# A change to a kernel

A Trainium2 kernel in raw Bass. Each change is traced through the code before it is run; then its result is given, and at the end why.

## The inputs

From the reference program:

~~~python
D_MODEL = 1024
BATCH = 1
SEQ = 256
DEPTH = 2
HEAD_DIM = 64
A_HEADS = 8
A_KV_HEADS = 2
B_GROUPS = ((128, 1), (512, 4), (2048, 16))
B_HEADS_PER_GROUP = 4
B_HEADS = len(B_GROUPS) * B_HEADS_PER_GROUP
GRID_W = 64
ROPE_THETA = 10000.0
Q_BLOCK = 128
N_EXPERTS = 16
N_GROUPS = 4
EXPERTS_PER_GROUP = N_EXPERTS // N_GROUPS
TOP_K = 2
D_EXPERT = 256
LN_EPS = 1e-5
RMS_EPS = 1e-6
DN_ALPHA = (2.0 * DEPTH) ** 0.25
DN_BETA = (8.0 * DEPTH) ** -0.25
A_Q = A_HEADS * HEAD_DIM
A_KV = A_KV_HEADS * HEAD_DIM
B_W = B_HEADS * HEAD_DIM
B_OUT = B_HEADS_PER_GROUP * HEAD_DIM
N_IN = A_Q + 2 * A_KV + 3 * B_W + 2 * D_MODEL
IN_SPLITS = (A_Q, A_Q + A_KV, A_Q + 2 * A_KV, A_Q + 2 * A_KV + B_W,
             A_Q + 2 * A_KV + 2 * B_W, A_Q + 2 * A_KV + 3 * B_W)
CHUNK = 64
N_A_LAYERS = max(1, DEPTH // 2)
N_B_LAYERS = DEPTH - N_A_LAYERS
GLA_HEADS = 4
GLA_DK = D_MODEL // 2 // GLA_HEADS
GLA_DV = D_MODEL // GLA_HEADS
GLA_GATE_RANK = 16
GLA_GATE_TAU = 16.0
DIFF_HEADS = 8
def setup_inputs(seed=0):
    out = dict(first_inputs(seed))
    for name, value in second_inputs(seed + 1).items():
        if name != "x":
            out[name + "_2"] = value
    return out
def setup_inputs(seed=0):
    import zlib
    import numpy as np
    out = dict(_drawn_inputs(seed))
    spreads = {}
    factors = {'b_ada': 3.032,
     'q_norm_g': 8.0,
     'k_norm_g': 8.0,
     'a_b_gate_2': 4.058,
     'a_g_norm_2': 7.878,
     'b_lam_k1_2': 2.88,
     'b_lam_q2_2': 64.0,
     'b_lam_k2_2': 200.0,
     'b_g_sub_2': 22.014,
     'moe_b_group_2': 7.162,
     'moe_b_router_2': 8.0}
    for name, (base, spread) in spreads.items():
        noise = np.random.default_rng([zlib.crc32(name.encode()), seed]).standard_normal(out[name].shape)
        drawn = base * np.exp(spread * noise) if base else spread * noise
        out[name] = jnp.asarray(drawn.astype(out[name].dtype))
    for name, factor in factors.items():
        out[name] = (out[name] * factor).astype(out[name].dtype)
    return out
~~~

## The kernel

This version passes the check below. Parts that the changes do not touch are left out, as marked.

~~~python
import math
from contextlib import ExitStack
import numpy as np
import concourse.bass as bass
from concourse import mybir
F32 = mybir.dt.float32
F32R = mybir.dt.float32r
I32 = mybir.dt.int32
ALU = mybir.AluOpType
ACT = mybir.ActivationFunctionType
AX = mybir.AxisListType.X
P = 128
T = 256
TT = T // P
D = 1024
KD = D // P
DEPTH = 2
HD = 64
A_HEADS, A_KV = 8, 2
B_GROUPS = ((128, 1), (512, 4), (2048, 16))
NG, BH = len(B_GROUPS), 4
B_HEADS = NG * BH
NE = 16
F_1, F_2 = 256, 512
CHUNK = 64
GH, GDK, GDV = 4, 128, 256
LR = 16
DH = 8
DDV = 128
BUCKETS, MAX_DIST = 32, 128
ALPHA = (2.0 * DEPTH) ** 0.25
SCALE = HD ** -0.5
LAMBDA_INIT = 0.8 - 0.6 * math.exp(-0.3)
BIG = 1e30
FAR = 1e33
TINY = 1.1754944e-38
# ... lines 37 to 43 stand in the diff
CAP = P // 2
PAIRS = NE // 2
MOE_SLOTS_1 = NE * 3 // 2
MOE_SLOTS_2 = NE * 3
ADA_FIRST = [(0, n) for n in range(4)]
ADA_IN_MIXER = [[(0, n) for n in range(4, 10)] + [(1, n) for n in range(4)] + [(0, 10), (0, 11)],
                [(1, n) for n in range(4, ADA_SLOTS)]]
ADA_BEHIND_IN = [[0, 1, 1, 2, 2, 3, 4], [0, 1, 2, 3, 4]]
ADA_SUMMED_AFTER_IN = [[1, 2, 2, 3, 3, 4, 5], [1, 2, 3, 4, 5]]
ADA_AROUND_ROPE = [((1, 2), (3, 4), (5, 6)), ((1, 2), (3,), (4,))]
ATTENTION_SLOTS = [
    (("ada", 0), ("gate", 0), ("ada", 1), ("gate", 1), ("ada", 2), ("gate", 2), ("ada", 3), ("gate", 3), ("ada", 4)),
    (("ada", 0), ("gate", 0), ("ada", 1), ("gate", 1), ("ada", 2), ("gate", 2), ("gate", 3))]
ADA_AT_STEP = [3, 1]
ADA_BY_DVE = [1, 0]
ADA_LATE = [10, 11]
SLOTS = {}
N_SLOTS = 0
for _name, _n in (
    [("ada_first", len(ADA_FIRST))]
    + [(f"{w}{l}", n) for l in range(DEPTH) for w, n in
     (("in", IN_SLOTS + len(ADA_BEHIND_IN[l])), *((f"{what}{i}_", 1) for what, i in ATTENTION_SLOTS[l]),
      ("pa", 1), ("pb", 1), ("out", 2), ("moe", MOE_SLOTS_1))]
    + [("gla_in", 6), ("gla_out", 2), ("moe2", MOE_SLOTS_2), ("v", 1), ("kvq", 1), ("kvq_rest", 3), ("v_rest", 1), ("diff_out", 2), ("moe3", MOE_SLOTS_2)]
):
    SLOTS[_name] = N_SLOTS
    N_SLOTS += _n
CONST = {}
N_CONST = 0
for _name, _n in (("ident", P), ("eps_ln", 1), ("eps_rms", 1), ("one", 1), ("cos", TT * 32), ("sin", TT * 32),
                  ("later", P), ("before", P), ("place", CAP), ("in_chunk", 2), ("visible", 3 * P),
                  ("partition", 1), ("behind", 16), ("fold", 32), ("bucket", W), ("dist0", TT * T), ("dist1", T), ("dist2", T),
                  ("spare", W)):
    CONST[_name] = (N_CONST, _n)
    N_CONST += _n
VECS = {}
N_VECS = 0
for _name, _n in (("qn0", HD), ("qn1", HD), ("kn0", HD), ("kn1", HD), ("router_bias", NE),
                  ("lq1", HD), ("lk1", HD), ("lq2", HD), ("lk2", HD), ("b_group0", 4),
                  ("b_router0", NE), ("b_group1", 4), ("b_router1", NE)):
    VECS[_name] = (N_VECS, _n)
    N_VECS += _n
N_EARLY_VECS = VECS["b_group0"][0]
COLS = {}
N_COLS = 0
for _name, _n in (("c", KD), ("router", KD * 32), *((f"mix{l}", 2 * KD) for l in range(DEPTH)),
                  *((f"b_ada{l}", 6 * KD) for l in range(DEPTH)), ("route0", KD * 32), ("route1", KD * 32), ("lr", KD * LR), ("g_sub", 1), ("g_norm", KD),
                  *((f"norm{i}", 2 * KD) for i in range(4))):
    COLS[_name] = (N_COLS, _n)
    N_COLS += _n
N_EARLY_COLS = COLS["route0"][0]
ROWS = {}
N_ROWS = 0
for _name, _n in (("ada0", W), ("ada1", W), ("gate2", W), ("b_gate", W), ("rel", DH)):
    ROWS[_name] = (N_ROWS, _n)
    N_ROWS += _n
def in_slot(l, b):
    return SLOTS[f"in{l}"] + b + sum(x < b for x in ADA_BEHIND_IN[l])
def ada_slot(l, i):
    b = ADA_BEHIND_IN[l][i]
    return in_slot(l, b) + 1 + i - ADA_BEHIND_IN[l].index(b)
def ada_index(l, i):
    return len(ADA_BEHIND_IN[l]) + i
def ada_before(l):
    return len(ADA_FIRST) + sum(len(ADA_IN_MIXER[i]) for i in range(l))
def alibi_slope(h):
    return 2.0 ** (-8.0 * (h + 1) / B_HEADS)
MOE_NAMES = ("moe0", "moe1", "moe2", "moe3")
def pair_slots(fc):
    return fc + fc // 2
class Counts:
    def __init__(self):
        self.own, self.others = {}, {}
    def made(self, sem):
# ... lines 118 to 130 left out
OPEN = {RING: ((SLOTS["moe0"] + 2, SLOTS["in1"]), (SLOTS["moe1"] + 2, N_SLOTS)),
        RING + 1: ((SLOTS["moe0"] + 2, SLOTS["in1"]), (SLOTS["moe1"] + 2, SLOTS["gla_in"]),
                   (SLOTS["moe2"] + 4, SLOTS["v"]), (SLOTS["moe3"] + 4, N_SLOTS)),
        RING + 2: ((SLOTS["gla_in"] + 3, N_SLOTS),),
        RING + 3: ((0, SLOTS["ada0_0"]),),
        RING + 4: ((SLOTS["gla_out"], N_SLOTS),)}
BANKS = RING + len(OPEN)
def ring_order():
    banks, rounds, last = [], [], [-RING + b for b in range(RING)] + [None] * len(OPEN)
    for s in range(N_SLOTS):
        for b, spans in OPEN.items():
            inside = any(first <= s < end for first, end in spans)
            if inside and last[b] is None:
                last[b] = -N_SLOTS
# ... lines 145 to 148 left out
        last[b] = s
# ... lines 150 to 154 left out
    for first, end in OPEN.get(b, ()):
# ... lines 156 to 160 left out
def build(nc, x, consts, vecs, cols, rows, ln_vecs, stream, rel_rows, out):
    with ExitStack() as ctx:
# ... lines 163 to 169 left out
        ring = [sb(f"ring{i}", SLOT) for i in range(RING)]
        x_sb, ln_sb = (sb(n, 2 * D) for n in ("x_sb", "ln_sb"))
        (xn_sb, xn_r), (ht_sb, ht_r), (mt_sb, mt_r) = (sb_twin(n, 2 * D) for n in ("xn_sb", "ht_sb", "mt_sb"))
# ... lines 173 to 266 left out
        WP2 = [area[:, 8192 + 512 * i:8192 + 512 * i + 3 * P] for i in range(2)]
        PT2 = [area[:, 9216 + 512 * i:9216 + 512 * i + 3 * P] for i in range(2)]
        SEEN = (slice(0, P), slice(P, 3 * P))
        SQ2 = area[:, 13312:13312 + W].rearrange("p (t e d) -> p t e d", t=TT, e=2)
        STD2, RSTD2 = (s[:, 0:TT * DH].rearrange("p (t h) -> p t h", t=TT) for s in (std, rstd))
        RELB = cut(10240, DH, 3 * P)
        REL8 = mt_sb[0:DH, 0:W]
        TMP = ada_acc[:, :]
        work = [ctx.enter_context(nc.psum_tensor(f"work{i}", [P, W], F32)) for i in range(4)]
        acc = [ctx.enter_context(nc.psum_tensor(f"acc{i}", [P, W], F32)) for i in range(4)]
        LATE_BANKS = [acc[0], work[3]]
        FIRST_BANKS = [work[1:3], [acc[3], work[3]]]
        slot_loaded = [sem(f"slot_loaded{i}") for i in range(BANKS)]
        slot_used = [sem(f"slot_used{i}") for i in range(BANKS)]
        bank_filled = [sem(f"bank_filled{i}") for i in range(4)]
        bank_drained = [sem(f"bank_drained{i}") for i in range(4)]
        acc_filled, acc_drained = sem("acc_filled"), sem("acc_drained")
        first_loaded, inputs_loaded, tables_loaded, consts_set = (
            sem(n) for n in ("first_loaded", "inputs_loaded", "tables_loaded", "consts_set"))
        act_chain, dve_chain, pool_chain = sem("act_chain"), sem("dve_chain"), sem("pool_chain")
        ln_loaded, ln_used, rows_loaded = sem("ln_loaded"), sem("ln_used"), sem("rows_loaded")
        ada_ready, ada_used, silu_spread = (sem(n) for n in ("ada_ready", "ada_used", "silu_spread"))
        ada_by_pool, late_filled, late_drained = (sem(n) for n in ("ada_by_pool", "late_filled", "late_drained"))
        fill_filled = [sem(f"fill_filled{i}") for i in range(3)]
        fill_drained = [sem(f"fill_drained{i}") for i in range(3)]
        scores_ready, scores_taken, flip_ready, pt_by_dve, pt_by_act = (
            sem(n) for n in ("scores_ready", "scores_taken", "flip_ready", "pt_by_dve", "pt_by_act"))
        values_ready, values_taken, sig_ready = (sem(n) for n in ("values_ready", "values_taken", "sig_ready"))
        u_ready = sem("u_ready")
        var_ready, std_ready, xn_ready = sem("var_ready"), sem("std_ready"), sem("xn_ready")
        max_ready, prob_ready, diff_ready = sem("max_ready"), sem("prob_ready"), sem("diff_ready")
        qk_ready, mt_ready = sem("qk_ready"), sem("mt_ready")
        logit_ready, comb_ready = sem("logit_ready"), sem("comb_ready")
        xt_flipped, ht_by_act, raw_taken = (sem(n) for n in ("xt_flipped", "ht_by_act", "raw_taken"))
        parts_summed, parts_by_act, logits_summed, logits_made, scores_made = (
            sem(n) for n in ("parts_summed", "parts_by_act", "logits_summed", "logits_made", "scores_made"))
        rows_split, rows_ready, tokens_scaled = sem("rows_split"), sem("rows_ready"), sem("tokens_scaled")
        counted, place_ready = sem("counted"), sem("place_ready")
        exp_ready, lse_ready = sem("exp_ready"), sem("lse_ready")
        chosen_ready, overflow_ready = sem("chosen_ready"), sem("overflow_ready")
        x_hi_ready, x_lo_ready, place_flipped, place_t_ready = (
            sem(n) for n in ("x_hi_ready", "x_lo_ready", "place_flipped", "place_t_ready"))
        sel_ready, gathered, xg_by_act, xg_by_dve = (
            sem(n) for n in ("sel_ready", "gathered", "xg_by_act", "xg_by_dve"))
        comb_summed, comb_slot_ready, place_spread, back_ready = (
            sem(n) for n in ("comb_summed", "comb_slot_ready", "place_spread", "back_ready"))
        silu_ready, act_ready, act_flipped, act_t_ready = (
            sem(n) for n in ("silu_ready", "act_ready", "act_flipped", "act_t_ready"))
        half_summed, y_hi_ready, y_lo_ready = (
            sem(n) for n in ("half_summed", "y_hi_ready", "y_lo_ready"))
        def overflow_sems(name):
            return dict((what, sem(f"{name}_{what}")) for what in (
                "rest_ready", "steps_done", "comb_spread", "loaded", "summed", "silu", "product", "act"))
        REST = [overflow_sems(f"moe{i}") for i in range(4)]
        gate_abs, gate_log, log_decay_ready, k_decayed, state_ready = (
            sem(n) for n in ("gate_abs", "gate_log", "log_decay_ready", "k_decayed", "state_ready"))
        kv_ready, o_ready, o_taken, gla_ready, gla_flipped, gla_mt_ready = (
            sem(n) for n in ("kv_ready", "o_ready", "o_taken", "gla_ready", "gla_flipped", "gla_mt_ready"))
        half_ready = sem("half_ready")
        lam_sums, lam_exps = sem("lam_sums"), sem("lam_exps")
        rel_row_ready, rel_stored, rel_loaded = (
            sem(n) for n in ("rel_row_ready", "rel_stored", "rel_loaded"))
        out_ready, out_stored = sem("out_ready"), sem("out_stored")
        block = ctx.enter_context(nc.Block())
        N_FIRST, N_INPUTS = 3, 1
        N_EARLY = P + 3
        def slot(s):
            return ring[RING_BANK[s]]
        @block.sync
        def _(sp):
            sp.dma_start(col_early, cols[:, 0:N_EARLY_COLS]).then_inc(first_loaded, 16)
            sp.dma_start(cst[:, 0:N_EARLY], consts[:, 0:N_EARLY]).then_inc(first_loaded, 16)
            sp.dma_start(col[:, :], cols[:, N_EARLY_COLS:N_COLS]).then_inc(first_loaded, 16)
            sp.dma_start(slot(0)[:, :], stream[0, :, :]).then_inc(slot_loaded[RING_BANK[0]], 16)
            sp.dma_start(slot(1)[:, :], stream[1, :, :]).then_inc(slot_loaded[RING_BANK[1]], 16)
            sp.dma_start(X, x.rearrange("(t p) d -> p t d", p=P)).then_inc(inputs_loaded, 16)
            sp.dma_start(slot(2)[:, :], stream[2, :, :]).then_inc(slot_loaded[RING_BANK[2]], 16)
            for s in range(RING, N_SLOTS):
                b = RING_BANK[s]
                if first_of_span(s) and b == RING + 2:
                    sp.wait_ge(rel_row_ready, 1)
                elif first_of_span(s) and b == RING + 4:
                    sp.wait_ge(k_decayed, 1)
                elif first_of_span(s):
                    sp.wait_ge(acc_filled, 4 * (2 * sum(s >= SLOTS[name] for name in MOE_NAMES) - 1))
                if nth_round(s) > 1:
                    sp.wait_ge(slot_used[b], nth_round(s) - 1)
                sp.dma_start(ring[b][:, :], stream[s, :, :]).then_inc(slot_loaded[b], 16)
            for t in range(TT):
                sp.wait_ge(out_ready, t + 1)
                sp.dma_start(out[t * P:(t + 1) * P, :], X[:, t, :]).then_inc(out_stored, 16)
            sp.wait_ge(out_stored, 16 * TT)
        @block.gpsimd
        def _(pool):
            pool.memset(ones[:, :], 1.0).then_inc(consts_set, 1)
            pool.memset(silu_wide[:, :], 0.0).then_inc(consts_set, 1)
            def load_ln(n):
                if n:
                    pool.wait_ge(ln_used, n)
                pool.dma_start(LNV, bass.AP(ln_vecs.tensor, n * 2 * D, [[0, P], [D, 2], [1, D]]))\
                    .then_inc(ln_loaded, 16)
            pool.wait_ge(slot_loaded[RING_BANK[3]], 16 * nth_round(3))
            pool.dma_start(row[:, :], rows).then_inc(rows_loaded, 16)
            pool.wait_ge(slot_loaded[RING_BANK[5]], 16 * nth_round(5))
            pool.dma_start(vec_early, bass.AP(vecs.tensor, 0, [[0, P], [1, N_EARLY_VECS]])).then_inc(tables_loaded, 16)
            pool.dma_start(vec[:, :], bass.AP(vecs.tensor, N_EARLY_VECS, [[0, P], [1, N_VECS - N_EARLY_VECS]]))\
                .then_inc(tables_loaded, 16)
            pool.dma_start(cst[:, N_EARLY:CONST["spare"][0]], consts[:, N_EARLY:CONST["spare"][0]]).then_inc(tables_loaded, 16)
            load_ln(0)
            n_chain, n_done = [0], [0]
            def ada(l, i):
                s = SLOTS[f"ada{i}_{l}"]
                n = ada_before(l) + ada_index(l, i)
                pool.wait_ge(slot_loaded[RING_BANK[s]], 16 * nth_round(s))
                a = ada_acc[:, (n % 2) * W:(n % 2 + 1) * W]
                w = slot(s)[:, :]
                by_k = w.rearrange("p (k n) -> p k n", k=KD)
                pool.tensor_tensor(by_k, by_k, silu_c[:, :, None].to_broadcast([P, KD, W]), ALU.mult).then_inc(pool_chain, 1)
                for half in (SLOT // 2, SLOT // 4):
                    pool.wait_ge(pool_chain, n_chain[0] + 1)
                    n_chain[0] += 1
                    pool.tensor_tensor(w[:, 0:half], w[:, 0:half], w[:, half:2 * half], ALU.add).then_inc(pool_chain, 1)
                n_chain[0] += 1
                pool.wait_ge(pool_chain, n_chain[0])
                pool.wait_ge(ada_used, n - 1)
                pool.tensor_tensor(a, w[:, 0:W], w[:, W:2 * W], ALU.add).then_inc(ada_by_pool, 1)
                n_done[0] += 1
                pool.wait_ge(ada_by_pool, n_done[0])
                pool.memset(scrap[:, n:n + 1], 0.0).then_inc(slot_used[RING_BANK[s]], 1)
            def low_part(number):
                pool.wait_ge(x_hi_ready, TT * number + 1)
                pool.tensor_tensor(X_LO[:, 0, :], XN[:, 0, :], X_HI[:, 0, :], ALU.subtract).then_inc(x_lo_ready, 1)
            pool.wait_ge(act_chain, 1)
            for l in range(DEPTH):
                for i in range(ADA_BY_DVE[l], len(ADA_IN_MIXER[l]) - len(ADA_BEHIND_IN[l])):
                    ada(l, i)
                low_part(l)
                load_ln(2 * l + 1)
# ... lines 405 to 413 stand in the diff
            load_ln(6)
            for h in range(DH):
                for qt in range(TT):
                    pool.dma_start(RELB[:, h, SEEN[qt]],
                                   bass.AP(rel_rows.tensor, h * P * W + T - 1 - P * qt, [[W - 1, P], [1, (qt + 1) * P]]))\
                        .then_inc(rel_loaded, 16)
            low_part(3)
            load_ln(7)
        @block.tensor
        def _(pe):
            C = Counts()
            J = Jobs()
            acc_groups = [0]
            pe.wait_ge(first_loaded, 16 * N_FIRST)
            pe.wait_ge(consts_set, 2)
            transposed_jobs = []
            def part_transposed(k):
                if transposed_jobs and k % 2 == 0:
                    pe.wait_ge(*transposed_jobs.pop(0))
            def natural(dst, src, w, c0, n, t, last=None, ks=range(KD)):
                for k in ks:
                    part_transposed(k)
                    ins = pe.matmul(dst, src[:, k, t * P:(t + 1) * P], w[:, k, c0:c0 + n],
                                    start=k == 0, stop=k == KD - 1)
                if last is not None:
                    ins.then_inc(last, 1)
            def natural_by_parity(dst, w, c0, n, r, last=None):
                tokens = HT.rearrange("p k (i r) -> p k r i", r=2)
                for k in range(KD):
                    ins = pe.matmul(dst, tokens[:, k, r, :], w[:, k, c0:c0 + n], start=k == 0, stop=k == KD - 1)
                if last is not None:
                    ins.then_inc(last, 1)
            def flipped(dst, src, w, c0, last=None, ks=KD, k0=0, n=P):
                for k in range(ks):
                    part_transposed(k)
                    ins = pe.matmul(dst, w[:, k, c0:c0 + n], src[:, k0 + k, :], start=k == 0, stop=k == ks - 1)
                if last is not None:
                    ins.then_inc(last, 1)
                return ins
            def begin():
                j = J.take()
                if j >= 4:
                    pe.wait_ge(bank_drained[j % 4], nth(j - 4))
                return j, work[j % 4], bank_filled[j % 4]
            def weights(s):
                pe.wait_ge(slot_loaded[RING_BANK[s]], 16 * nth_round(s))
                return slot(s)[:, :].rearrange("p (k n) -> p k n", k=KD)
            def flip_tokens(t, banks=None):
                for half in range(2):
                    pe.wait_ge(xn_ready, C.seen(xn_ready))
                    bank = banks[half] if banks else acc[t + 2 * half]
                    for k in range(4):
                        c = (4 * half + k) * P
                        ins = pe.transpose(bank[:, k * P:(k + 1) * P], XN[:, t, c:c + P], ident)
                    ins.then_inc(xt_flipped, 1)
            def flip_rows(t, half, ready):
                sums, count = ready
                pe.wait_ge(sums, count + 2 * t + half + 1)
                for k in range(4):
                    c = (4 * half + k) * P
                    ins = pe.transpose(acc[t + 2 * half][:, k * P:(k + 1) * P], X[:, t, c:c + P], ident)
                ins.then_inc(xt_flipped, 1)
            def await_tokens():
                transposed_jobs.extend((ht_by_act, C.seen(ht_by_act)) for _ in range(KD // 2))
            def two_flipped(s, c0, src=HT, last_use=False):
                j, bank, filled = begin()
                w = slot(s)[:, :].rearrange("p (k n) -> p k n", k=KD)
                ins = flipped(bank[:, 0:T], src, w, c0)
                flipped(bank[:, T:2 * T], src, w, c0 + P, filled)
                if last_use:
                    release(s)
            def one_natural(s, c0, n, t, src=HT, last_use=False):
                j, bank, filled = begin()
                w = slot(s)[:, :].rearrange("p (k n) -> p k n", k=KD)
# ... lines 488 to 535 left out
            def moe(number, fc):
# ... lines 537 to 601 left out
                def spread_places(b):
                    for i in range(2):
                        for e in range(2):
                            at = 2 * (2 * b + i) + e
                            ins = pe.matmul(work[3][e * CAP:(e + 1) * CAP, i * T:(i + 1) * T],
                                            cst[0:NE, at:at + 1].to_broadcast([NE, CAP]),
# ... lines 608 to 658 left out
                def all_tokens():
# ... lines 660 to 671 left out
                    for b in range(PAIRS):
                        if b >= 2:
                            pe.wait_ge(rest["comb_spread"], TT + b - 1)
                        for i in range(2):
                            for t in range(TT):
                                ins = pe.matmul(work[b % 2][:, i * T + t * P:i * T + (t + 1) * P],
                                                over_comb[:, t, 2 * b + i:2 * b + i + 1].to_broadcast([P, P]), ident,
# ... lines 679 to 739 left out
            def ada_sums(l, n, bank, filled):
# ... lines 741 to 743 left out
                if (n // 2) % 3 == 2:
                    pe.matmul(bank[:, :], ones[:, :], a, start=True, stop=False)
                    ins = pe.matmul(bank[:, :], one_hot.to_broadcast([ADA_SLOTS, P]), bias, start=False, stop=True)
# ... lines 747 to 979 left out
            pe.matmul(bank[0:DH, :], rows_("rel", BUCKETS), cst[0:BUCKETS, CONST["bucket"][0]:CONST["bucket"][0] + W],
# ... lines 981 to 1215 left out
        def _(act):
            C = Counts()
            J = Jobs()
            act.wait_ge(first_loaded, 16 * N_FIRST)
# ... lines 1220 to 1430 left out
            for l in range(DEPTH):
# ... lines 1432 to 1461 left out
                def gate(i):
                    if l == 0 and i == 0:
                        act.wait_ge(slot_used[RING + 3], RING_BANK.count(RING + 3))
# ... lines 1465 to 1468 left out
                    else:
                        s = SLOTS[f"gate{i // 2}_{l}"]
                        act.activation(SIG[:, 2 * i, :], bank[:, 0:T], ACT.Copy).then_inc(slot_used[RING_BANK[s]], 1)
                        act.activation(SIG[:, 2 * i + 1, :], bank[:, T:2 * T], ACT.Copy).then_inc(drained, 1)
                def ada_end(step):
                    if step < ADA_AT_STEP[l]:
                        ada_out(*ADA_IN_MIXER[l][ada_index(l, step)], *fill())
                def exps_a(p):
                    act.wait_ge(max_ready, C.seen(max_ready))
                    for e in range(2):
                        for qt in range(TT):
                            m = p % 2 * 4 + 2 * e + qt
                            ins = act.activation(PB_A[p % 2][e][:, qt, :], work[e][:, qt * T:(qt + 1) * T],
                                                 ACT.Exp, bias=neg_max[:, m:m + 1])
                    ins.then_inc(prob_ready, 1)
                def exps_b(p):
                    for e in range(2):
                        act.wait_ge(max_ready, C.seen(max_ready))
                        for qt in range(TT):
                            m = p * 4 + 2 * e + qt
                            probs = PB_B[p][e][:, qt, :]
                            ins = act.activation(probs, probs, ACT.Exp, bias=neg_max[:, m:m + 1])
                    ins.then_inc(prob_ready, 1)
                def take_flipped(dst):
                    act.wait_ge(flip_ready, C.seen(flip_ready))
                    n = TT * dst.shape[2]
                    act.activation(dst.rearrange("p k q -> p (k q)"), work[3][:, 0:n], ACT.Copy).then_inc(pt_by_act, 1)
                gate(0)
                exps_a(0)
                gate(1)
                take_flipped(PT_A[0][1])
                ada_end(0)
                exps_a(1)
                take_flipped(PT_A[1][1])
                exps_a(2)
                gate(2)
                take_flipped(PT_A[0][1])
                ada_end(1)
                exps_a(3)
                gate(3)
                take_flipped(PT_A[1][1])
                gate(4)
                ada_end(2)
                ada_end(3)
                exps_b(0)
                gate(5)
                gate(6)
                take_flipped(PT_B[1][0])
                take_flipped(PT_B[1][1])
                ada_end(4)
                take_flipped(PT_B[1][2])
                exps_b(1)
                gate(7)
                C.seen(flip_ready, NG)
                act.wait_ge(fill_drained[(fills[0] - 1) % 3], (fills[0] - 1) // 3 + 1)
                act.wait_ge(fill_drained[(fills[0] - 2) % 3], (fills[0] - 2) // 3 + 1)
                act.wait_ge(fill_drained[(fills[0] - 3) % 3], (fills[0] - 3) // 3 + 1)
                sig = SIG.rearrange("p (b c) t -> p b c t", b=2)
                for c in range(KD):
                    act.activation(sig[:, :, c, :], sig[:, :, c, :], ACT.Sigmoid).then_inc(sig_ready, 1)
                for _ in range(KD + 1):
                    J.take()
                table_for(ACT.Sqrt)
                modulation(3, 2)
                tokens_to_route(l, 2)
                moe(l, F_1 // P, ACT.Sigmoid, mod_col[:, 3 * KD:4 * KD], mod_col[:, 2 * KD:3 * KD])
            for t in range(TT):
                norm_root(t)
                take_tile(t, *norm_columns(0))
            copy_out(REL8, W, (0, DH))
            act.wait_ge(bank_drained[(J.j - 1) % 4], nth(J.j - 1))
            copy_out(GK[:, 0, :])
            copy_out(LRT, T, (0, LR))
            copy_out(GK[:, 1, :])
            for t in range(TT):
                J.take()
            act.activation(REL8[:, 0:1], REL8[:, 0:1], ACT.Copy).then_inc(rel_row_ready, 1)
            act.wait_ge(lam_sums, C.seen(lam_sums))
            act.activation(lam[:, 0:2], lam[:, 0:2], ACT.Exp).then_inc(lam_exps, 1)
            act.wait_ge(gate_abs, C.seen(gate_abs))
            act.activation(TMP, TMP, ACT.Exp, scale=-1.0).then_inc(act_chain, 1)
            act.wait_ge(act_chain, C.made(act_chain))
            act.activation(TMP, TMP, ACT.Ln, bias=const("one")).then_inc(gate_log, 1)
            copy_out(**pairs(GQT[:, 0:2, :]), scale=GDK ** -0.5)
            copy_out(**pairs(GQT[:, 2:4, :]), scale=GDK ** -0.5)
            for t in range(TT):
                copy_out(TMP[:, t * W:(t + 1) * W], func=ACT.Exp, scale=1.0 / 16.0)
            copy_out(area[:, 11520:11536], 16, func=ACT.Exp, scale=1.0 / 16.0)
            for b in range(2):
                for t in range(TT):
                    copy_out(GV[:, t, b * W:(b + 1) * W])
            def take_o(t):
                act.wait_ge(o_ready, t + 1)
                act.activation(XN[:, t, 0:W], acc[2][:, :], ACT.Copy)
                act.activation(XN[:, t, W:D], acc[3][:, :], ACT.Copy).then_inc(o_taken, 1)
            def head_root(t):
                act.wait_ge(var_ready, C.seen(var_ready))
                act.activation(std[:, t * GH:(t + 1) * GH], std[:, t * GH:(t + 1) * GH], ACT.Sqrt,
                               bias=const("eps_ln"), scale=1.0 / GDV).then_inc(std_ready, 1)
            copy_out(GR[:, 0, 0:W], func=ACT.Silu)
            copy_out(GR[:, 0, W:D], func=ACT.Silu)
            take_o(0)
            head_root(0)
            take_o(1)
            head_root(1)
# ... lines 1574 to 1580 stand in the diff
                    kd = 2 * kk + k
                    ins = act.activation(MT[:, kd, :], acc[kk][:, k * T:(k + 1) * T], ACT.Copy, scale=col_at(o + kd, 1))
                ins.then_inc(gla_mt_ready, 1)
            table_for(ACT.Sqrt)
            tokens_to_route(2, 1)
            moe(2, F_2 // P, None, *norm_columns(1))
            for t in range(TT):
                norm_root(t)
                take_tile(t, *norm_columns(2))
            o, _ = COLS["g_sub"]
            act.activation(lam[:, 4:5], col_at(o, 1), ACT.Copy, scale=1.0 - LAMBDA_INIT).then_inc(act_chain, 1)
            act.wait_ge(act_chain, C.made(act_chain))
            KT4, QT4 = (t.rearrange("p (m j) t -> p m j t", m=2) for t in (KT2, QT2))
            def exps_diff():
                for e in range(2):
                    act.wait_ge(max_ready, C.seen(max_ready))
                    for m in range(4):
                        mm = e * 4 + m
                        seen = SB2[e][:, m // 2 * 3 * P:(m // 2 + 1) * 3 * P][:, SEEN[m % 2]]
                        ins = act.activation(seen, seen, ACT.Exp,
                                             bias=neg_max[:, mm:mm + 1], accum_out=exp_sum[:, mm:mm + 1])
                    ins.then_inc(exp_ready, 1)
            def take_flipped_diff():
                act.wait_ge(flip_ready, C.seen(flip_ready))
                act.activation(PT2[1], acc[3][:, 0:3 * P], ACT.Copy).then_inc(pt_by_act, 1)
            def take_values_diff(p):
                j = J.take()
                act.wait_ge(bank_filled[j % 4], nth(j))
                act.activation(XN[:, :, 2 * p * DDV:2 * (p + 1) * DDV].rearrange("p t (e d) -> p e t d", e=2),
                               work[j % 4][:, :].rearrange("p (e t d) -> p e t d", e=2, t=TT), ACT.Copy)\
                   .then_inc(bank_drained[j % 4], 1)
            def half_root(i):
                act.wait_ge(var_ready, C.seen(var_ready))
                act.activation(STD2[:, :, 4 * i:4 * i + 4], STD2[:, :, 4 * i:4 * i + 4], ACT.Sqrt,
                               bias=const("eps_ln"), scale=1.0 / DDV).then_inc(std_ready, 1)
            copy_out(V2[:, 0, 0:W])
            copy_out(**pairs(KT4[:, :, 0, :]))
            copy_out(**pairs(QT4[:, :, 0, :]))
            copy_out(V2[:, 1, 0:W])
            copy_out(**pairs(KT4[:, :, 1, :]))
            exps_diff()
            copy_out(**pairs(QT4[:, :, 1, :]))
            copy_out(**pairs(KT4[:, :, 2, :]))
            take_flipped_diff()
            exps_diff()
            copy_out(**pairs(QT4[:, :, 2, :]))
            take_values_diff(0)
            copy_out(**pairs(KT4[:, :, 3, :]))
            take_flipped_diff()
            exps_diff()
            copy_out(**pairs(QT4[:, :, 3, :]))
            take_values_diff(1)
            half_root(0)
            copy_out(V2[:, 0, W:2 * W])
            take_flipped_diff()
            exps_diff()
            copy_out(V2[:, 1, W:2 * W])
            for kk in range(2):
                copy_out(**pairs(MT[:, 2 * kk:2 * kk + 2, :]), scale=lam[:, 4:5])
            take_values_diff(2)
            J.take()
            j = J.take()
            act.wait_ge(bank_filled[j % 4], nth(j))
            act.activation(PT2[1], work[j % 4][:, 0:3 * P], ACT.Copy).then_inc(bank_drained[j % 4], 1)
            take_values_diff(3)
            half_root(1)
            for kk in range(2, 4):
                copy_out(**pairs(MT[:, 2 * kk:2 * kk + 2, :]), scale=lam[:, 4:5])
            table_for(ACT.Sqrt)
            tokens_to_route(3, 1)
            moe(3, F_2 // P, None, *norm_columns(3))
            for t in range(TT):
                norm_root(t)
        @block.vector
        def _(dve):
# ... lines 1656 to 1658 left out
            dve.wait_ge(first_loaded, 16 * N_FIRST)
# ... lines 1660 to 1749 left out
            def weigh(dst, src, by):
                after(dve.tensor_tensor(dst, src, by[:, :, None].to_broadcast([P, KD, 32]), ALU.mult))
# ... lines 1752 to 1837 left out
            def ranks(dst, src, a):
                lead = route[:, 14 * 32:14 * 32 + a * 16].rearrange("p (a i j) -> p a i j", a=a, i=4)
                behind = const("behind").rearrange("p (i j) -> p i j", i=4)
                dve.tensor_tensor(lead, src[:, :, None, :].to_broadcast([P, a, 4, 4]), src[:, :, :, None].to_broadcast([P, a, 4, 4]),
                                  ALU.subtract).then_inc(dve_chain, 1)
                dve.wait_ge(dve_chain, C.made(dve_chain))
                dve.tensor_tensor(lead, lead, behind[:, None, :, :].to_broadcast([P, a, 4, 4]), ALU.is_ge).then_inc(dve_chain, 1)
# ... lines 1845 to 1847 left out
            def choose(rank, best):
# ... lines 1849 to 1852 left out
                dve.scalar_tensor_tensor(by_group(chosen), by_group(rank), 1.5,
                                         g_rank.rearrange("p t g -> p (t g)")[:, :, None].to_broadcast([P, TT * 4, 4]),
                                         ALU.is_lt, ALU.mult).then_inc(chosen_ready, 1)
                dve.wait_ge(chosen_ready, C.made(chosen_ready))
            def combine(scores, divisor):
# ... lines 1858 to 1868 left out
                dve.tensor_tensor(route_comb, share, top[:, :, None].to_broadcast([P, TT, NE]), ALU.mult).then_inc(comb_ready, 1)
                dve.wait_ge(comb_ready, C.made(comb_ready))
            def route_first(l):
# ... lines 1872 to 1875 left out
                dve.tensor_tensor(sel, scores, bias[:, None, :].to_broadcast([P, TT, NE]), ALU.add).then_inc(dve_chain, 1)
# ... lines 1877 to 1889 left out
            def route_second(l):
                logits = LOGITS.rearrange("p (t n) -> p t n", t=TT)
                rank = rt(5)
                dve.tensor_tensor(gl, logits[:, :, 0:4], vector_(f"b_group{l}")[:, None, :].to_broadcast([P, TT, 4]),
                                         ALU.add).then_inc(dve_chain, 1)
                dve.wait_ge(dve_chain, C.made(dve_chain))
                dve.tensor_tensor(el, logits[:, :, 4:20],
                                         vector_(f"b_router{l}")[:, None, :].to_broadcast([P, TT, NE]), ALU.add).then_inc(dve_chain, 1)
# ... lines 1898 to 1900 left out
            def before_exps():
                dve.tensor_reduce(top_g, gl, AX, ALU.max).then_inc(dve_chain, 1)
                dve.wait_ge(dve_chain, C.made(dve_chain))
                dve.tensor_tensor(ex[:, :, 0:4], gl, top_g[:, :, None].to_broadcast([P, TT, 4]), ALU.subtract).then_inc(dve_chain, 1)
# ... lines 1905 to 1907 left out
                for t in range(TT):
                    ins = dve.tensor_tensor(ex[:, t, 4:20].rearrange("p (g e) -> p g e", g=4), el[:, t].rearrange("p (g e) -> p g e", g=4),
                                            top_e[:, t, :, None].to_broadcast([P, 4, 4]), ALU.subtract)
# ... lines 1911 to 1917 left out
            def experts(number, fc, scale, shift, before_combine, combine_now, between=()):
# ... lines 1919 to 1928 left out
                def select(d):
                    dve.tensor_tensor(SEL[:, :, d * 4 * CAP:(d + 1) * 4 * CAP].rearrange("p t (e n) -> p t e n", e=4),
                                      place[:, :, 4 * d:4 * d + 4, None].to_broadcast([P, TT, 4, CAP]),
                                      const("place")[:, None, None, :].to_broadcast([P, TT, 4, CAP]),
# ... lines 1933 to 2033 left out
            for l in range(DEPTH):
# ... lines 2035 to 2050 left out
                for t in range(TT):
                    dve.tensor_tensor(qk[:, t], qk[:, t], rstd[:, 10 * t:10 * t + 10, None].to_broadcast([P, 10, HD]),
                                             ALU.mult).then_inc(dve_chain, 1)
                    dve.wait_ge(dve_chain, C.made(dve_chain))
                    dve.tensor_tensor(qk[:, t, 0:8], qk[:, t, 0:8],
                                             vector_(f"qn{l}")[:, None, :].to_broadcast([P, 8, HD]), ALU.mult).then_inc(dve_chain, 1)
                    dve.wait_ge(dve_chain, C.made(dve_chain))
                    dve.tensor_tensor(qk[:, t, 8:10], qk[:, t, 8:10],
                                             vector_(f"kn{l}")[:, None, :].to_broadcast([P, 2, HD]), ALU.mult).then_inc(dve_chain, 1)
                    dve.wait_ge(dve_chain, C.made(dve_chain))
                    pr = qk[:, t].rearrange("p h (i two) -> p h i two", two=2)
                    cos = const("cos")[:, t * 32:(t + 1) * 32][:, None, :].to_broadcast([P, 10, 32])
                    sin = const("sin")[:, t * 32:(t + 1) * 32][:, None, :].to_broadcast([P, 10, 32])
# ... lines 2064 to 2248 left out
            dve.wait_ge(rel_loaded, 16 * DH * TT)
            for h in range(DH):
# ... lines 2251 to 2298 left out
            def scale_half(i):
# ... lines 2300 to 2302 left out
                for t in range(TT):
                    v = XN[:, t, i * W:(i + 1) * W].rearrange("p (h d) -> p h d", h=4)
                    dve.tensor_tensor(v, v, RSTD2[:, t, 4 * i:4 * i + 4, None].to_broadcast([P, 4, DDV]), ALU.mult)\
# ... lines 2306 to 2398 left out
def kernel(**inputs):
    import concourse.bacc as bacc
    from concourse.bass_utils import run_bass_kernel_spmd
    a = {k: np.asarray(v) for k, v in inputs.items()}
    slots = []
    def put(m):
        slot = np.zeros((P, SLOT), m.dtype)
        slot[:, :m.shape[1]] = m
        slots.append(slot)
    def put_pairs(gate, up, down):
        fc = gate.shape[2] // P
        ks = KD // fc
        for e in range(0, NE, 2):
            for q in range(fc):
                put(np.concatenate([m[e + i][k * P:(k + 1) * P] for k in range(q * ks, (q + 1) * ks)
                                    for i in range(2) for m in (gate, up)], 1))
            for d in range(0, fc, 2):
                put(np.concatenate([down[e + i][f * P:(f + 1) * P] for f in (d, d + 1) for i in range(2)], 1))
    def put_columns(w):
        for c in range(0, w.shape[1], W):
            put(blocked(w[:, c:c + W]))
    def put_ada(which):
        for l, n in which:
            put(blocked(a["w_ada"][l][:, n * W:(n + 1) * W]))
    put_ada(ADA_FIRST)
    for l in range(DEPTH):
        for b in range(IN_SLOTS):
            put(blocked(a["w_in"][l][:, b * W:(b + 1) * W]))
            put_ada([piece for piece, at in zip(ADA_IN_MIXER[l], ADA_BEHIND_IN[l]) if at == b])
        for what, i in ATTENTION_SLOTS[l]:
            if what == "gate":
                put(blocked(a["w_in"][l][:, (IN_SLOTS + i) * W:(IN_SLOTS + i + 1) * W]))
            else:
                put_ada([ADA_IN_MIXER[l][ada_index(l, i)]])
        put(blocked(a["w_branch_a"][l]))
        put(blocked(a["w_branch_b"][l]))
        put_columns(a["w_out"][l])
        put_pairs(a["w_exp_gate"][l], a["w_exp_up"][l], a["w_exp_down"][l])
    def put_experts(l):
        put_pairs(a["moe_w_gate_2"][l], a["moe_w_up_2"][l], a["moe_w_down_2"][l])
    put_columns(a["a_w_in_2"][0][:, W:2 * W])
    put_columns(a["a_w_in_2"][0][:, :W])
    put_columns(a["a_w_in_2"][0][:, 2 * W:6 * W])
    put_columns(a["a_w_out_2"][0])
    put_experts(0)
    def put_heads(i):
        half = DH * HD
        put(blocked(np.concatenate([m[:, o + i * P:o + (i + 1) * P] for m in (a["kv_w_2"], a["b_w_q_2"][0])
                                    for o in (0, half)], 1)))
    put_columns(a["kv_w_2"][:, 2 * W:3 * W])
    put_heads(0)
    for i in range(1, 4):
        put_heads(i)
    put_columns(a["kv_w_2"][:, 3 * W:])
    put_columns(a["b_w_out_2"][0])
    put_experts(1)
    stream = np.stack(slots)
    cols = np.concatenate(
        [a["c"].reshape(KD, P).T, blocked(to_32(a["w_router"]))]
        + [a[n][l].reshape(KD, P).T for l in range(DEPTH) for n in ("ln1_g", "ln1_b")]
        + [a["b_ada"][l].reshape(6 * KD, P).T for l in range(DEPTH)]
        + [blocked(to_32(np.concatenate([a["moe_w_group_2"][l], a["moe_w_router_2"][l]], 1))) for l in range(DEPTH)]
        + [blocked(a["a_w_in_2"][0][:, 6 * W:]), a["b_g_sub_2"][0].reshape(DDV, 1), a["a_g_norm_2"][0].reshape(KD, P).T]
        + [v.reshape(KD, P).T for v in (a["ln2_g"][1], a["ln2_b"][1], *(
            a[n][l][i] for l, i in ((0, 0), (0, 1), (1, 0)) for n in ("ln_g_2", "ln_b_2")))], 1)
    rows = np.zeros((32, N_ROWS), a["b_ada"].dtype)
    for name, m in (("ada0", a["b_ada"][0].reshape(ADA_SLOTS, W)), ("ada1", a["b_ada"][1].reshape(ADA_SLOTS, W)),
                    ("gate2", a["a_w_gate2_2"][0]), ("b_gate", a["a_b_gate_2"]), ("rel", a["rel_table_2"])):
        o, n = ROWS[name]
        rows[:m.shape[0], o:o + n] = m
    vecs = np.concatenate([v.reshape(-1) for v in (
        a["q_norm_g"][0], a["q_norm_g"][1], a["k_norm_g"][0], a["k_norm_g"][1], a["router_bias"],
        a["b_lam_q1_2"], a["b_lam_k1_2"], a["b_lam_q2_2"], a["b_lam_k2_2"],
        a["moe_b_group_2"][0], a["moe_b_router_2"][0], a["moe_b_group_2"][1], a["moe_b_router_2"][1])])[None]
    ln_vecs = np.stack(
        [np.stack([a[f"ln{i}_g"][l], a[f"ln{i}_b"][l]]) for l in range(DEPTH) for i in (1, 2)]
# ... lines 2475 to 2481 stand in the diff
    out = nc.dram_tensor("out_x", (T, D), F32, kind="ExternalOutput").ap()
    build(nc, aps["x"], aps["consts"], aps["vecs"], aps["cols"], aps["rows"], aps["ln_vecs"], aps["stream"],
          rel_rows, out)
    r = run_bass_kernel_spmd(nc, [{f"in_{n}": v for n, v in arrays.items()}], core_ids=[0])
    return r.results[0]["out_x"].reshape(1, T, D)
~~~

## The check

Each version is built for the chip and then run in the instruction-level simulator with its race detector on. The run must end, and the outputs must be finite and agree with the reference within bounds. A version can fail by a data race, a semaphore race, a deadlock, NaN or inf, wrong values, a read of memory that it has not written, or a refusal by the build. The simulator fills memory that was never written with NaN and refuses most reads of bytes that still belong to an earlier tile. The race detector takes semaphore waits and drains, with what follows from them, as order. Queue order serves between TensorE's matmuls and transposes, except in the row-tile case below; on another engine it does not order a compute instruction's write after an earlier compute instruction's read, whatever the distance. It also counts as data races, when nothing orders them, two engines on one PSUM bank and 32-partition quadrant, reads included; two matmuls from different row tiles of one tiling mode into one bank and quadrant; and two Pool instructions in which different Q7 cores both read or both write the same 16 partitions, the cores being counted from each operand's start partition. A wait on an engine's compute instruction covers its earlier compute instructions. Most reads of SBUF or PSUM bytes last written under another tensor's name are refused, padding included.

## Change 1, to the kernel above

~~~diff
--- before.py
+++ after.py
@@ -37,7 +37,7 @@
 LN_EPS, RMS_EPS = 1e-5, 1e-6
 W = 512
 SLOT = 4096
-RING = 3
+RING = 4
 ADA_SLOTS = 6 * D // W
 IN_SLOTS = 6
 GATE_SLOTS = 4
@@ -405,9 +405,10 @@
                 if l == 0:
                     load_ln(2)
             pool.wait_ge(rel_row_ready, 1)
-            pool.dma_start(rel_rows.rearrange("(h q) j -> h q j", h=DH),
-                           REL8[:, None, :].to_broadcast([DH, P, W])).then_inc(rel_stored, 16)
-            pool.wait_ge(rel_stored, 16)
+            for h in range(0, DH, 4):
+                pool.dma_start(rel_rows[h * P:(h + 4) * P, :].rearrange("(h q) j -> h q j", h=4),
+                               REL8[h:h + 4, None, :].to_broadcast([4, P, W])).then_inc(rel_stored, 16)
+            pool.wait_ge(rel_stored, 16 * 2)
             load_ln(4)
             low_part(2)
             load_ln(5)
@@ -1574,7 +1575,7 @@
             copy_out(GR[:, 1, 0:W], func=ACT.Silu)
             copy_out(GR[:, 1, W:D], func=ACT.Silu)
             o, _ = COLS["g_norm"]
-            act.wait_ge(rel_stored, 16)
+            act.wait_ge(rel_stored, 16 * 2)
             for kk in range(KD // 2):
                 act.wait_ge(gla_flipped, kk + 1)
                 for k in range(2):
@@ -2475,7 +2476,7 @@
         + [np.stack([a["ln_g_2"][l][i], a["ln_b_2"][l][i]]) for l in range(DEPTH) for i in range(2)])
     arrays = {"x": a["x"].reshape(T, D), "consts": constants(), "vecs": vecs, "cols": np.ascontiguousarray(cols),
               "rows": rows, "ln_vecs": ln_vecs, "stream": stream}
-    nc = bacc.Bacc("TRN2", target_bir_lowering=False, num_devices=1)
+    nc = bacc.Bacc("TRN2", target_bir_lowering=False, num_devices=1, dynamic_dma_scratch_size=1024)
     aps = {n: nc.dram_tensor(f"in_{n}", v.shape, mybir.dt.from_np(v.dtype), kind="ExternalInput").ap()
            for n, v in arrays.items()}
     rel_rows = nc.dram_tensor("rel_rows", (DH * P, W), F32, kind="Internal").ap()
~~~

### Trace

1. Hunks in order.
 - `RING = 3` becomes 4. This touches `ring` (one more `SLOT` buffer), the `OPEN` keys (now 4 to 8), `BANKS` (8 to 9), `slot_loaded`, `slot_used`, `RING_BANK`, and every loop or index written with `RING`.
 - Pool: one store of `REL8` into `rel_rows` becomes two, for h = 0 and 4. Each covers 4 partitions of `REL8` and 512 rows of `rel_rows`. The Pool wait on `rel_stored` goes from 16 to 32.
 - ScalarE: its wait on `rel_stored` goes from 16 to 32.
 - Builder: `dynamic_dma_scratch_size=1024` is added.

2. The ring buffer's size. `SLOT` is 4096 fp32 elements, so one more ring buffer costs 16384 bytes per partition. The Trainium skill gives the descriptor scratch as 16 KiB per partition. If the new argument is that size in bytes, 15360 bytes come back and the net growth is 1024 bytes. The full total cannot be formed, because the allocations at lines 163 to 169 and 173 to 266 are left out. Space stays open as a small risk of a refusal.

3. Semaphores. `slot_loaded` and `slot_used` grow from 8 to 9 entries each, so two are added. The printed declarations come to 18 for the slots, 8 for the work banks, 32 for `REST`, and 98 for the others, which is 156. The chip has 256 per NeuronCore, of which some are reserved. The left-out lines show no sign of more, so this is no likely refusal.

4. The bank numbers under `RING = 4`. `last` starts as [-4, -3, -2, -1] followed by five `None`. `OPEN` is keyed `RING` to `RING + 4`, and the users of extra banks are relative as well: `b == RING + 2`, `b == RING + 4`, and `slot_used[RING + 3], RING_BANK.count(RING + 3)`. These move together to 6, 8 and 7. The selection lines 145 to 148 are left out, so the exact bank of each slot cannot be confirmed from print. Nothing printed here disagrees with the shift.

5. The loader on the sync queue. It has a prologue that names slots by literal: `sp.dma_start(slot(0)...)`, `slot(1)`, `slot(2)`. The rest comes from `for s in range(RING, N_SLOTS)`.
 - With `RING = 3`: the prologue loads 0, 1, 2 and the loop's first trip is s = 3. Every slot is loaded once.
 - With `RING = 4`: the prologue is unchanged and loads 0, 1, 2. The loop's first trip is s = 4, the next is 5, and the last is N_SLOTS - 1.
 Is slot 3 loaded anywhere else? The diff adds no `dma_start` from `stream`. The printed Pool code issues DMAs for `rows`, `vecs`, `consts`, `ln_vecs` and `rel_rows` only. Slot 3 has no load in the sync block, which is printed whole.

6. Does anything need slot 3? On the host, `put_ada(ADA_FIRST)` places four pieces first, so slot 3 is `(0, 3)` of the first modulation. On Pool, right after the two memsets and before any table load, stands `pool.wait_ge(slot_loaded[RING_BANK[3]], 16 * nth_round(3))`. So Pool itself waits for the load that step 5 found missing, and it is met within the first instructions.

7. Could a later load into the same bank satisfy that wait? Call the bank b and slot 3's round r = `nth_round(3)`. Earlier rounds in b can supply at most 16(r - 1). The next slot s in b has round r + 1, which is above 1, so the loader first runs `sp.wait_ge(slot_used[b], nth_round(s) - 1)`, that is `slot_used[b] >= r`. That value needs slot 3 itself to be released, since each round gives one release. A consumer of slot 3 that follows the printed pattern, such as `weights(s)`, waits for `slot_loaded[b] >= 16 * r` before it works. So the load waits for the release, the release waits for the count, and the count waits for the load. This holds for any value of b that the left-out selection gives. With the likely order, slot 0 takes bank 7, whose `last` becomes -N_SLOTS, slots 1 and 2 take banks 0 and 1, and slot 3 takes bank 2 in round 1. The wait is then for 16, and bank 2 stays at 0.

8. What else stalls behind it? Pool never issues `pool.dma_start(row[:, :], rows)` or the table loads, so `rows_loaded`, `tables_loaded` and `ln_loaded` stay at 0. The sync queue halts at the next slot of bank b. `out_ready` cannot be reached, and `sp.wait_ge(out_stored, 16 * TT)` cannot either. This is a hang on every schedule, with no race needed to reach it.

9. The split `rel_rows` store. For h = 0 the rows are 0 to 511, from `REL8` partitions 0 to 3. For h = 4 they are 512 to 1023, from partitions 4 to 7. Together they cover the 1024 rows of `(DH * P, W)`, with no overlap. `REL8` is `mt_sb[0:DH, 0:W]`, written by `copy_out(REL8, ...)` and signalled by `rel_row_ready`, which Pool awaits before both. The source repeats q with a zero step, which is legal for a source.

10. The two waits on `rel_stored`. The two DMAs give 16 each, so 32 is the full total. Both share the semaphore, and the Trainium skill warns that intermediate values of two DMAs in flight tell nothing. Both waiters ask for 32, so ScalarE may overwrite `MT`, and Pool may read `rel_rows` back, only after both have landed. This part closes.

11. The smaller descriptor scratch. Each half of the store has 4 × 128 = 512 rows of 2 KiB, and `load_ln` has 128 runs. The Trainium skill names too many descriptors for the carveout on the Pool queue as a cause of hangs. It does not say how many fit in the reduced size, so this stays unresolved, and it lies behind step 6 in time.

12. Weighing. The certain fault is slot 3: loads 0 to 2 are literal and the loop now starts at 4. Pool's third printed instruction waits for ever, and no later increment can stand in for the missing one. The only thing that could come earlier is a refusal over the 1 KiB of step 2 or the builder's handling of the scratch size, which nothing printed shows. The forecast is a hang.

Verdict before the run: it deadlocks (chance of passing: 3 in 100).

### Result

The version was refused by the build.

~~~text
ValueError: This dma_start needs 129 read and 129 write descriptors per DMA engine (4 in use): one per contiguous run of the last dimension, plus one for the semaphore. On the nc.gpsimd queue each engine's descriptor ring holds 63 (dynamic_dma_scratch_size / 16 - 1). Split it into several dma_starts, or make the runs longer. It runs on the largest number of engines, up to 16, that divides the size of the outermost dimension of size > 1 in both out and in_ (their shapes follow, out first): a multiple of 16 in both uses them all. Too many descriptors (out, then in_) for APs rel_rows and mt_sb with shapes [512, 1, 512] and [4, 128, 512]; aps [[512, 512], [1, 1], [1, 512]] and [[2048, 4], [0, 128], [1, 512]]
  line 2484, in kernel: build(nc, aps["x"], aps["consts"], aps["vecs"], aps["cols"], aps["rows"], aps["ln_vecs"], aps["stream"],
  line 359, in build: @block.gpsimd
  line 409, in _: pool.dma_start(rel_rows[h * P:(h + 4) * P, :].rearrange("(h q) j -> h q j", h=4),
~~~

## Trying a fix

The message says that a ring on the `nc.gpsimd` queue holds 63 descriptors: 1024 / 16 - 1. The changed `rel_rows` store puts `REL8[h:h + 4]` outermost, so 4 engines share 4 * 128 = 512 runs: 128 each, plus one for the semaphore, is 129. The line `dynamic_dma_scratch_size=1024` set the limit, and the split into two is too coarse for it. A repair that stays on the `nc.gpsimd` queue needs at most 62 runs per engine with the small scratch kept. One head per DMA makes the 128 repetitions outermost: 8 runs plus one on 16 engines. Eight DMAs then end at `16 * DH`, which both waiters must ask for. Behind the refusal, steps 5 to 7 of the trace hold: slot 3 is never loaded, so the loop must start at 3.

~~~diff
--- before.py
+++ after.py
@@ -342,5 +342,5 @@
             sp.dma_start(X, x.rearrange("(t p) d -> p t d", p=P)).then_inc(inputs_loaded, 16)
             sp.dma_start(slot(2)[:, :], stream[2, :, :]).then_inc(slot_loaded[RING_BANK[2]], 16)
-            for s in range(RING, N_SLOTS):
+            for s in range(3, N_SLOTS):
                 b = RING_BANK[s]
                 if first_of_span(s) and b == RING + 2:
@@ -406,8 +406,8 @@
                     load_ln(2)
             pool.wait_ge(rel_row_ready, 1)
-            for h in range(0, DH, 4):
-                pool.dma_start(rel_rows[h * P:(h + 4) * P, :].rearrange("(h q) j -> h q j", h=4),
-                               REL8[h:h + 4, None, :].to_broadcast([4, P, W])).then_inc(rel_stored, 16)
-            pool.wait_ge(rel_stored, 16 * 2)
+            for h in range(DH):
+                pool.dma_start(rel_rows[h * P:(h + 1) * P, :].rearrange("(h q) j -> h q j", h=1),
+                               REL8[h:h + 1, None, :].to_broadcast([1, P, W])).then_inc(rel_stored, 16)
+            pool.wait_ge(rel_stored, 16 * DH)
             load_ln(4)
             low_part(2)
@@ -1576,5 +1576,5 @@
             copy_out(GR[:, 1, W:D], func=ACT.Silu)
             o, _ = COLS["g_norm"]
-            act.wait_ge(rel_stored, 16 * 2)
+            act.wait_ge(rel_stored, 16 * DH)
             for kk in range(KD // 2):
                 act.wait_ge(gla_flipped, kk + 1)
~~~

Each store needs 9 descriptors per engine against 63, and `load_ln` needs 9, so the printed Pool DMAs fit. Eight increments of 16 match both waits at 128. Slot 3 now passes through the loop, as it did with `RING = 3`, with its own round check. The build had already passed the allocations, so space should hold. The remaining risk is a left-out line that assumes three ring buffers, or trouble with the one-partition source; neither looks likely. Chance of passing: 80 in 100.

The patched version passed the check.

The run confirms that the patched stores and loop start pass the check together; it was not run on a chip. The patch cures the refusal and keeps the fourth ring buffer and the small scratch, with eight stores in place of two. "so the loop must start at 3" is too strong: a `slot(3)` load in the prologue would also serve. No run showed the slot 3 hang or tested that hunk alone.

## Why change 1 failed

Whether a Pool DMA fits goes by descriptors per engine, a rule that the message states, and not by the number of DMAs. Before the change the single store also put 1024 / 8 = 128 runs on each engine, but the default scratch, 16 KiB in the Trainium skill, allows 1023. The second rule: the loader's loop has to start where the literal loads end, which `RING` gave only while it was 3.

On a chip. The build refuses this version, so no program exists and nothing reaches a chip.

The trace in hindsight. Step 11 reached the right place, counted "4 × 128 = 512 rows of 2 KiB", and stopped at "It does not say how many fit in the reduced size". The skill's DMA page gives a descriptor as 16 bytes, so 1024 bytes hold at most 64, and it gives the rule for the engine count. The step also assumed that the matter "lies behind step 6 in time", though a refusal by the build comes before any instruction runs. Step 12 allowed that "the builder's handling of the scratch size" could come earlier, but set it aside with "which nothing printed shows", although that count shows it.

Step 5's second fault stands in the code: `range(RING, N_SLOTS)` starts at 4 after literal loads of 0, 1 and 2. The hang forecast from it was never run.

To carry over. When a change shrinks `dynamic_dma_scratch_size`, compute the read and write descriptors per engine for every plain Pool copy: contiguous runs divided by the engine count, plus one, against size / 16 - 1. The engine count is the largest number up to 16 that divides the outermost dimension of size above 1 on both sides, except for some direct Pool copies that the DMA page gives all 16. Splitting a DMA along its outermost dimension may cut the engines as fast as the runs.
